# A change to a kernel

A Trainium2 kernel in raw Bass. Each change is traced through the code before it is run; then its result is given, and at the end why.

## The inputs

From the reference program:

~~~python
D_MODEL = 1024
BATCH = 1
SEQ = 1024
DEPTH = 2
DEC_BATCH = 8
DEC_SEQ = 1
PAST_LEN = 4096
PAGE_SIZE = 128
N_AB = (DEPTH + 1) // 2
N_C = DEPTH // 2
SB_HEADS = 8
SB_HEAD_DIM = 64
SB_WIDTH = SB_HEADS * SB_HEAD_DIM
SB_BLOCK = 128
SB_LOGIT_BIAS_INIT = -8.0
GDN_HEADS = 4
GDN_DK = 128
GDN_DV = 128
GDN_WIDTH = GDN_HEADS * GDN_DV
GDN_CONV_DIM = GDN_HEADS * (2 * GDN_DK + GDN_DV)
CONV_W = 4
GDN_CHUNK = 64
AB_SIZES = (SB_WIDTH, SB_WIDTH, SB_WIDTH, SB_WIDTH, GDN_CONV_DIM, GDN_WIDTH, GDN_HEADS, GDN_HEADS)
AB_IN = 4 * SB_WIDTH + GDN_CONV_DIM + GDN_WIDTH + 2 * GDN_HEADS
AB_OUT = SB_WIDTH + GDN_WIDTH
RET_HEADS = 4
RET_DK = D_MODEL // RET_HEADS
RET_DV = 2 * D_MODEL // RET_HEADS
RET_WIDTH = RET_HEADS * RET_DV
RET_CHUNK = 128
ROPE_BASE = 10000.0
C_SIZES = (RET_HEADS * RET_DK, RET_HEADS * RET_DK, RET_WIDTH, RET_WIDTH)
C_IN = 2 * RET_HEADS * RET_DK + 2 * RET_WIDTH
MEM_LEN = 256
XA_HEADS = 4
XA_HEAD_DIM = D_MODEL // XA_HEADS
NORM_EPS = 1e-6
~~~

The reference program's inputs, by name, type and shape:

~~~text
x_prompt: float32 [1, 1024, 1024]
x_sample: float32 [8, 1, 1024]
mem_prompt: float32 [1, 256, 1024]
cache_sb_k: float32 [1, 320, 128, 8, 64]
cache_sb_v: float32 [1, 320, 128, 8, 64]
state_gdn: float32 [1, 8, 4, 128, 128]
state_gdn_conv: float32 [1, 8, 3, 1536]
state_ret: float32 [1, 8, 4, 256, 512]
cache_mem_k: float32 [2, 8, 256, 4, 256]
cache_mem_v: float32 [2, 8, 256, 4, 256]
page_table: int32 [8, 32]
norm_mix_g: float32 [2, 1024]
norm_xa_g: float32 [2, 1024]
w_in_ab: float32 [1, 1024, 4104]
sb_logit_bias: float32 [1, 8]
conv_w_gdn: float32 [1, 4, 1536]
gdn_a_log: float32 [1, 4]
gdn_dt_bias: float32 [1, 4]
gdn_norm_g: float32 [1, 128]
w_out_ab: float32 [1, 1024, 1024]
w_in_c: float32 [1, 1024, 6144]
ret_norm_g: float32 [1, 512]
w_out_c: float32 [1, 2048, 1024]
xa_wq: float32 [2, 1024, 1024]
xa_wk: float32 [2, 1024, 1024]
xa_wv: float32 [2, 1024, 1024]
xa_wo: float32 [2, 1024, 1024]
norm_final_g: float32 [1024]
~~~

## The kernel

This version passes the check below. Parts that the changes do not touch are left out, as marked.

~~~python
import concourse.bass as bass
import numpy as np
from concourse import mybir
from contextlib import ExitStack
from dataclasses import dataclass
D = 1024
T = 1024
S = 8
NT = T + S
MEM = 256
PAST_PAGES = 32
PAGE = 128
# ... lines 13 to 17 left out
KT = D // 128
NCH = 3
# ... lines 20 to 29 left out
C_Q, C_K, C_V, C_PLAIN, C_Z, C_TILES = 0, 8, 16, 32, 32, 48
# ... lines 31 to 56 left out
    on = (p // 32 == p % 32 // 8) & (np.arange(512)[None, :] // 64 == p % 8)
# ... lines 58 to 84 left out
class Kit:
# ... lines 86 to 95 left out
        for kt in range(KT):
            sp.dma_start(self.y[:, kt, :], src[tile0 + kt, :, 0:CH]).then_inc(self.y_in[kt], 16)
    def early_cross(self, xq, kv, kv0, mem_k, s0, layer):
        def then(sp, t, mm_done, done, stored):
# ... lines 100 to 113 left out
        return then
# ... lines 115 to 143 left out
def pair_views(k, hi, lo):
    t1 = (hi[:, 0:4, CH:2 * CH], lo[:, 0:4, CH:2 * CH])
# ... lines 146 to 152 left out
def linear(k, w, w0, n_tiles, hi, lo, funcs, out, next_weights, beside):
# ... lines 154 to 157 left out
    with ExitStack() as ctx:
        def sem(name):
            return k.semaphore(k.name(name))
# ... lines 161 to 163 left out
        t1, t2, t4 = pair_views(k, hi, lo)
        t3 = (t3_words[:, 0], t3_words[:, 1])
        b11, b21, b22 = ((m[0], m[1]) for m in ((hi[:, 0:4, 0:CH], lo[:, 0:4, 0:CH]), (hi[:, 4:8, 0:CH], lo[:, 4:8, 0:CH]),
                                                (hi[:, 4:8, CH:2 * CH], lo[:, 4:8, CH:2 * CH])))
# ... lines 168 to 180 left out
        whole = {HALF_A11: r11, HALF_A12: r12, HALF_A22: r22, HALF_S2: f2, HALF_S1: f1, HALF_S3: f3, HALF_A21: r21,
                 HALF_S4: f4}
# ... lines 183 to 200 left out
        assert funcs[0][1] is AF.Copy and funcs[1][1] is AF.Silu
# ... lines 202 to 205 left out
        def _(sp):
# ... lines 207 to 216 left out
            for i in range(P):
# ... lines 218 to 222 left out
                else:
                    sp.wait_ge(lo_done, nth[i, HALF_A21])
                    sp.wait_ge(s_done, 4 * (i + 1))
                    k.early_weights(sp, next_weights)
# ... lines 227 to 370 left out
        def _(pe):
            def product(o, ws, xs, first, final, more=False):
                for t in range(4):
                    a, b = 128 * t, 128 * t + 128
                    pe.matmul(o, ws[0][:, a:b], xs[0][:, t, :], start=first and t == 0, stop=False, skip_group_check=more)
                    pe.matmul(o, ws[0][:, a:b], xs[1][:, t, :], start=False, stop=False, skip_group_check=more)
                    last = pe.matmul(o, ws[1][:, a:b], xs[0][:, t, :], start=False, stop=final and t == 3,
                                     skip_group_check=more)
                return last
            std_top = (hi[:, 0:4, 2 * CH:NT], lo[:, 0:4, 2 * CH:NT])
            std_bottom = (hi[:, 4:8, 2 * CH:NT], lo[:, 4:8, 2 * CH:NT])
# ... lines 382 to 392 left out
                if i:
                    pe.wait_ge(out21, i)
                else:
                    pe.wait_ge(t4_lo, 1)
                product(D_, a22, t4, True, True).then_inc(mm_done, 1)
                pe.wait_ge(copy_done, i + 1)
                product(A, a12, b21, False, True, more=True).then_inc(mm_done, 1)
                pe.wait_ge(lo_done, nth[i, HALF_S2])
                if i:
                    pe.wait_ge(u3_done, i)
                product(B, s2, t2, True, True).then_inc(mm_done, 1)
                pe.wait_ge(lo_done, nth[i, HALF_S1])
                if i:
                    pe.wait_ge(out12, i)
                product(E, s1_s4, t1, True, True).then_inc(mm_done, 1)
                pe.wait_ge(lo_done, nth[i, HALF_S3])
                pe.wait_ge(u2_done, i + 1)
                if i == 0:
                    pe.wait_ge(t3_lo, 1)
                product(B, s3, t3, False, True, more=True).then_inc(mm_done, 1)
                pe.wait_ge(lo_done, nth[i, HALF_A21])
                if i:
                    pe.wait_ge(out_std1, i)
                product(F1, a21, std_top, True, False)
                product(F1, a22, std_bottom, False, True).then_inc(mm_done, 1)
                pe.wait_ge(lo_done, nth[i, HALF_S4])
                pe.wait_ge(out22, i + 1)
                product(E, s1_s4, b22, False, True, more=True).then_inc(mm_done, 1)
        for u in range(2):
            k.raw_n[u] += n_tiles // 2
@dataclass
class Pass:
    w: object
    w0: int
# ... lines 427 to 433 stand in the diff
    RAW = 2
    PASS = NCH * KT
    N = PASS * len(passes)
    LOADS = [p for p in passes if p.load]
    R = len(LOADS)
    RES = PASS * R
    SQ0 = RES - PASS
    NORMED = final is not None or R < len(passes)
    RATE = 2 if final else 1
    END = N + (KT if final else 3)
    gain, g_col = (final[0:2] if final else passes[-1].norm or (None, 0))
    with ExitStack() as ctx:
        def sb(name, shape, dt=f32):
            return ctx.enter_context(nc.sbuf_tensor(k.name(name), shape, dt))
        def sem(name):
            return k.semaphore(k.name(name))
        raw, loaded, w_seen = k.raw, k.raw_in, list(k.raw_n)
        y, y_in, y_seen = k.y, k.y_in, list(k.y_n)
        w_hi, w_lo = (k.w_halves[:, KT * KT * 128 * j:KT * KT * 128 * (j + 1)].rearrange("p (t n) -> p t n", t=KT)
                      for j in range(2))
        sq = sb("sq", [128, 2, CH])
        scaled_x = sb("scaled", [128, 4, CH])
# ... lines 456 to 461 stand in the diff
             "w_hi_done", "w_lo_done", "mm_done", "x_hi_done", "x_lo_done", "resid_done", "sq_done", "add_done", "sum_done",
             "log_done", "r_done", "scaled_done", "n_hi_done", "n_lo_done", "out_done", "first_high", "first_low"))
        def cols(c):
            return slice(CH * c, CH * c + CH)
        def chunk_of(n):
            return n // KT % NCH
        def acc(n):
            return ps[:, n % BANKS, 0:CH]
        def sum_at(n):
            c = (n - SQ0) // KT - 1
            return c if NORMED and 0 <= c < NCH and (n - SQ0) % KT == (3 if n < N else 2) else None
        def norm_at(n):
            found = []
            for c in range(NCH):
                first = SQ0 + KT * (c + 1) + (4 if SQ0 + KT * (c + 1) < N else 3)
                if NORMED and first <= n < first + KT // RATE:
                    found += [(c, RATE * (n - first) + j) for j in range(RATE)]
            return found
        def weight_at(n):
            found = [m for m in (n + 2,) if 2 <= m < KT]
            for p in range(1, len(passes)):
                t = n - 1 - (PASS * p - KT)
                if 0 <= t < KT:
                    found.append(KT * p + t)
            return found
# ... lines 487 to 492 stand in the diff
            return scaled_x[:, kt % 4, :] if spill is None else k.x[:, kt, cols(c)]
        FIRST_TILE = (slice(0, 2 * 128), slice(2 * 128, KT * 128))
        def split_low(eng, m):
            eng.wait_ge(hi_done, m)
            return eng.tensor_tensor(w_lo[:, m % KT, :], raw[:, m % RAW, :], w_hi[:, m % KT, :].bitcast(f32), ALU.subtract)
        block = ctx.enter_context(nc.Block())
        @block.sync
        def _(sp):
            def weights(m):
                if m >= RAW:
                    sp.wait_ge(*low(m - RAW))
                p = passes[m // KT]
                sp.dma_start(raw[:, m % RAW, :], p.w[p.w0 + m % KT]).then_inc(loaded[m % RAW], 16)
            def inputs(q, kt):
                if q >= 1:
                    sp.wait_ge(x_lo_done, KT * (q - 1) + kt + 1)
                src, tile0 = LOADS[q // NCH].load
                sp.dma_start(y[:, kt, :], src[tile0 + kt, :, cols(q % NCH)]).then_inc(y_in[kt], 16)
            def store(n):
                j = n - RES
                sp.wait_ge(out_done, j + 1)
                p = passes[n // PASS]
                sp.dma_start(p.out[n % KT, :, cols(chunk_of(n))], y[:, j % 4, :]).then_inc(stored[j % 4], 16)
            def store_final(c, kt):
                sp.wait_ge(scaled_done, KT * c + kt + 1)
                sp.dma_start(final[2][kt - 1:kt + 1, :, cols(c)].rearrange("t p n -> p t n"),
                             scaled_x[:, (kt - 1) % 4:(kt - 1) % 4 + 2, :]).then_inc(stored[kt // 2 % 2], 16)
            if not ready:
                for kt in range(KT):
                    inputs(0, kt)
            for n in range(END):
                at = load_at(n)
                if at:
# ... lines 526 to 531 stand in the diff
                    m = n - 2
                    sp.wait_ge(resid_done, m + 1)
                    sp.dma_start(spill[m % KT, :, cols(chunk_of(m))], k.x[:, m % KT, cols(chunk_of(m))]
                                 ).then_inc(spilled[chunk_of(m)], 16)
                if next_weights and n == N - KT + 2:
                    sp.wait_ge(*low(KT * len(passes) - 1))
                    k.early_weights(sp, next_weights)
                if then and N - KT < n <= N:
                    then(sp, n - 1 - (N - KT), mm_done, n, stored)
                if final:
                    for c, kt in norm_at(n):
                        if kt % 2:
                            store_final(c, kt)
            if final:
                for u in range(2):
                    sp.wait_ge(stored[u], 16 * NCH * KT // 4)
            elif R < len(passes):
                for u in range(4):
                    sp.wait_ge(stored[u], 16 * (N - RES) // 4)
        @block.scalar
        def _(act):
            def high(m):
                act.wait_ge(loaded[m % RAW], 16 * (w_seen[m % RAW] + m // RAW + 1))
                if m >= KT:
                    act.wait_ge(mm_done, PASS * (m // KT) - KT + m % KT + 1)
                act.copy(w_hi[:, m % KT, :], raw[:, m % RAW, :]).then_inc(hi_done, 1)
            def input_high(q, kt):
                act.wait_ge(y_in[kt], 16 * (y_seen[kt] + q + 1))
                if q >= NCH:
                    act.wait_ge(mm_done, KT * (q - NCH) + KT)
                act.copy(hi[:, kt, cols(q % NCH)], y[:, kt, :]).then_inc(x_hi_done, 1)
            def square(n):
                j, t = n - SQ0, n % KT
                add = (KT - 1) * (j // KT) + t - 1
                act.wait_ge(resid_done, n + 1)
                if t and add >= 2:
                    act.wait_ge(add_done, add - 1)
                act.activation(sq[:, add % 2, :] if t else k.sumsq[:, cols(chunk_of(n))], k.x[:, t, cols(chunk_of(n))],
# ... lines 570 to 578 left out
            def normed_high(c, kt):
                act.wait_ge(scaled_done, KT * c + kt + 1)
                act.copy(hi[:, kt, cols(c)], normed(c, kt)).then_inc(n_hi_done, 1)
            def term_high(j, free):
                act.wait_ge(pre_done, free)
                act.wait_ge(mm_done, N - KT)
                act.copy(pair_views(k, hi, lo)[j][0], quarter(k, j, j)).then_inc(t_hi_done, 1)
# ... lines 586 to 594 left out
                input_high(0, part)
            input_high(0, 2)
            high(1)
            for kt in range(3, KT):
                input_high(0, kt)
            act.preload_act_table_set("natural_log_exp_and_others")
            for n in range(END):
                if sum_at(n) is not None:
                    inverse_root(sum_at(n))
                if RES < n <= N:
                    evacuate(n - 1)
                at = load_at(n)
                if at:
                    input_high(*at)
                for m in weight_at(n):
                    high(m)
                if SQ0 < n <= RES:
                    square(n - 1)
                if not final:
                    for c, kt in norm_at(n):
                        normed_high(c, kt)
                if spill is not None and n == N - 7:
                    term_high(1, 3)
                    term_high(0, 1)
        @block.gpsimd
        def _(pool):
            for m in range(1, KT * len(passes)):
                split_low(pool, m).then_inc(lo_done, 1)
        @block.vector
        def _(dve):
            def input_low(q, kt):
                dve.wait_ge(x_hi_done, KT * q + kt + 1)
                c = q % NCH
                dve.tensor_tensor(lo[:, kt, cols(c)], y[:, kt, :], hi[:, kt, cols(c)].bitcast(f32),
# ... lines 629 to 634 stand in the diff
                j, t = n - SQ0, n % KT
                add = (KT - 1) * (j // KT) + t - 1
                dve.wait_ge(sq_done, j + 1)
                if add:
                    dve.wait_ge(add_done, add)
                s = k.sumsq[:, cols(chunk_of(n))]
                dve.tensor_tensor(s, s, sq[:, add % 2, :], ALU.add).then_inc(add_done, 1)
            def scaled(c, kt):
                done = KT * c + kt
                dve.wait_ge(r_done, c + 1)
                if spill is not None:
                    dve.wait_ge(spilled[c], 16 * KT)
                if done >= 4 and final:
                    dve.wait_ge(stored[kt // 2 % 2], 16 * (done // 4))
                if done >= 4 and not final and spill is None:
                    dve.wait_ge(n_lo_done, done - 3)
                dve.scalar_tensor_tensor(normed(c, kt), k.x[:, kt, cols(c)], gain[:, g_col + kt:g_col + kt + 1],
                                         rstd[:, c % 2, :], ALU.mult, ALU.mult).then_inc(scaled_done, 1)
            def normed_low(c, kt):
                dve.wait_ge(n_hi_done, KT * c + kt + 1)
                dve.tensor_tensor(lo[:, kt, cols(c)], normed(c, kt), hi[:, kt, cols(c)].bitcast(f32),
                                  ALU.subtract).then_inc(n_lo_done, 1)
            def term(j):
                dst = ((0, 0), (0, 1), (1, 1), (1, 0))[j]
                a, b = (((0, 1), (0, 0)), ((1, 1), (0, 1)), ((1, 1), (0, 0)), ((1, 1), (1, 0)))[j]
                if j:
                    dve.wait_ge(pre_done, j)
                else:
                    dve.wait_ge(n_lo_done, 2 * KT)
                dve.tensor_tensor(quarter(k, *dst), quarter(k, *a), quarter(k, *b), ALU.subtract).then_inc(pre_done, 1)
            def term_low(j, n):
                dve.wait_ge(t_hi_done, n)
                view = pair_views(k, hi, lo)[j]
                dve.tensor_tensor(view[1], quarter(k, j, j), view[0].bitcast(f32), ALU.subtract).then_inc(t_lo_done, 1)
# ... lines 669 to 675 left out
            for n in range(END):
# ... lines 677 to 683 left out
                if not final:
# ... lines 685 to 688 left out
                if spill is not None and N - 11 <= n < N - 7:
                    term(n - (N - 11))
            if spill is not None:
# ... lines 692 to 694 left out
        def _(pe):
# ... lines 696 to 701 left out
            def product(n, kt):
                t, c, a, b = n % KT, chunk_of(n), kt * 128, kt * 128 + 128
                h, l = hi[:, kt, cols(c)], lo[:, kt, cols(c)]
# ... lines 705 to 718 left out
            for n in range(2, END):
                if sum_at(n) is not None:
# ... lines 721 to 723 left out
                if n % PASS < KT:
                    pe.wait_ge(*low(KT * (n // PASS) + n % KT))
# ... lines 726 to 733 left out
        for u in range(RAW):
            k.raw_n[u] += KT * len(passes) // RAW
        for kt in range(KT):
# ... lines 737 to 744 left out
def sb_prompt(k, ab, og, cache_k, cache_v, keep):
# ... lines 746 to 773 left out
    with ExitStack() as ctx:
        def sb(name, shape, dt=f32):
            return ctx.enter_context(nc.sbuf_tensor(k.name(name), shape, dt))
        def sem(name):
            return k.semaphore(k.name(name))
# ... lines 779 to 797 left out
        acc_done, sum_done, a_done, av_done, og_done, stored, zeroed = (
            sem(x) for x in ("acc", "sum", "a", "av", "og", "stored", "zeroed"))
# ... lines 800 to 806 left out
        def _(sp):
# ... lines 808 to 813 left out
            def store(p):
                sp.wait_ge(og_done, 2 * p + 2)
                sp.dma_start(og[p][:, 0:T], gated[:, :]).then_inc(stored, 16)
# ... lines 817 to 846 left out
            sp.dma_start(og[0:4, :, T:NT].rearrange("t p n -> p t n"), s_gated[:, :, :]).then_inc(s_stored, 16)
# ... lines 848 to 1148 left out
def head(k, x_t, mem_t, tables, w_ab, w_mem, gains, g_col, hi, lo, ab, mem_kv, keep):
# ... lines 1150 to 1156 left out
    with ExitStack() as ctx:
        def sb(name, shape, dt=f32):
            return ctx.enter_context(nc.sbuf_tensor(k.name(name), shape, dt))
        def sem(name):
            return k.semaphore(k.name(name))
# ... lines 1162 to 1214 left out
        def _(act):
# ... lines 1216 to 1239 left out
            for n in range(N):
# ... lines 1241 to 1246 left out
                if NORM_AT <= n < NORM_AT + KT:
                    kt = n - NORM_AT
                    act.wait_ge(y_done, kt + 1)
                    act.copy(hi[:, kt, :], x[:, kt, :]).then_inc(x_hi_done, 1)
                evacuate(n)
        @block.vector
        def _(dve):
# ... lines 1254 to 1257 left out
            def scaled(kt):
                dve.scalar_tensor_tensor(x[:, kt, :], x[:, kt, :], gains[:, g_col + kt:g_col + kt + 1], rstd[:, :],
                                         ALU.mult, ALU.mult).then_inc(y_done, 1)
            def low_input(kt):
                dve.wait_ge(x_hi_done, kt + 1)
                dve.tensor_tensor(lo[:, kt, :], x[:, kt, :], hi[:, kt, :].bitcast(f32),
# ... lines 1264 to 1287 left out
        def _(pe):
            pe.wait_ge(mem_lo_done, 1)
            for n in range(N):
                kind, t = HEAD_ORDER[n]
                pe.wait_ge(lo_done, n + 1)
                if same_bank(n) is not None:
# ... lines 1294 to 1297 left out
                mov, chunks, width = ((m_hi, m_lo), 1, MEM) if kind == "mem" else ((hi, lo), NCH, CH)
# ... lines 1299 to 1323 left out
def sample_buffers(k, ctx):
    nc, f32 = k.nc, k.f32
    def sb(name, shape, dt=f32):
        return ctx.enter_context(nc.sbuf_tensor(k.name(name), shape, dt))
# ... lines 1328 to 1339 left out
def weave(k, w_ab, hi, lo, ab, cache_k, cache_v, page_table, bias, keep):
# ... lines 1341 to 1350 left out
    with ExitStack() as ctx:
        def sb(name, shape, dt=f32):
            return ctx.enter_context(nc.sbuf_tensor(k.name(name), shape, dt))
        def sem(name):
            return k.semaphore(k.name(name))
# ... lines 1356 to 1565 left out
        def _(pe):
# ... lines 1567 to 1583 left out
            def chunk(n, c):
# ... lines 1585 to 1589 left out
                for kt in range(KT):
                    x, y = kt * 128, kt * 128 + 128
                    h, l = hi[:, kt, c * CH:c * CH + CH], lo[:, kt, c * CH:c * CH + CH]
# ... lines 1593 to 1635 left out
def gdn_front(k, ab, conv, conv_w, conv_buf, conv_s, a_log, dt_bias, beta, cols, gs, gc_rows):
# ... lines 1637 to 1640 left out
    with ExitStack() as ctx:
        def sb(name, shape):
            return ctx.enter_context(nc.sbuf_tensor(k.name(name), shape, f32))
        def sem(name):
            return k.semaphore(k.name(name))
# ... lines 1646 to 1655 left out
        w_in, small_in, zeroed, diag_done, chain, conv_done, pe_conv_done, chain_s, tail_done = (
            sem(n) for n in ("w_in", "small_in", "zeroed", "diag", "chain", "conv", "pe_conv", "chain_s", "tail"))
# ... lines 1658 to 1680 left out
        order = [m for pair in zip(range(NQK // GROUP), range(NQK // GROUP, N // GROUP)) for m in pair]
# ... lines 1682 to 1769 left out
        def _(dve):
# ... lines 1771 to 1827 left out
            for t in range(NQK):
# ... lines 1829 to 1832 left out
                dve.tensor_scalar(a, x[:, t, 0:T], w[:, t, 0:1], None, ALU.mult).then_inc(chain, 1)
                for j in range(1, TAPS):
                    dve.wait_ge(chain, (TAPS - 1) * t + j)
                    dve.scalar_tensor_tensor(a, x[:, t, j:j + T], w[:, t, j:j + 1], a, ALU.mult,
                                             ALU.add).then_inc(chain if j < TAPS - 1 else conv_done, 1)
# ... lines 1838 to 1898 left out
def gdn(k, ab, conv, conv_ends, og, gains, a_log, dt_bias, state_in, state_p, state_s, copies, next_weights):
    nc, ALU, AF, f32, ps = k.nc, k.ALU, k.AF, k.f32, k.ps
    NG = NCK * GH
    with ExitStack() as ctx:
        def sb(name, shape):
            return ctx.enter_context(nc.sbuf_tensor(k.name(name), shape, f32))
        beta = sb("beta", [128, NCK + 1, GH])
        cols = sb("cols", [128, 4, NG])
        gs = sb("gs", [128, 2, GH * S])
        with nc.sbuf_tensor(k.name("gc_rows"), [128, NG, 128], f32) as gc_rows:
            gdn_front(k, ab, conv, *conv_ends, a_log, dt_bias, beta, cols, gs, gc_rows)
            gdn_delta(k, conv, og, gains, ab, beta, cols, gs, gc_rows, state_in, state_p, state_s, copies, next_weights)
def gdn_delta(k, conv, og, gains, ab, beta, cols, gs, gc_rows, state_in, state_p, state_s, copies, next_weights):
# ... lines 1912 to 1917 left out
    with ExitStack() as ctx:
        def sb(name, shape):
            return ctx.enter_context(nc.sbuf_tensor(k.name(name), shape, f32))
        def sem(name):
            return k.semaphore(k.name(name))
# ... lines 1923 to 1933 left out
            sem(n) for n in ("kt", "vt", "kbed", "kd", "vbd", "w", "u", "wc", "uc", "er", "qe"))
# ... lines 1935 to 1996 left out
        def _(sp):
            def load(dst, j, i, landed):
# ... lines 1999 to 2003 left out
            def load_states(h):
                sp.dma_start(st[:, h], state_in[:, h].rearrange("s p n -> p s n")).then_inc(st_in[h], 16)
            def store_out(c):
                sp.wait_ge(out_done, c + 1)
                sp.dma_start(og[GH:2 * GH, :, CHUNK * c:CHUNK * c + width(c)].rearrange("t p n -> p t n"),
# ... lines 2009 to 2011 left out
            def store_states(h):
                sp.wait_ge(st_done, 2 * h + 2)
                sp.dma_start(state_s[:, h].rearrange("s p n -> p s n"), st[:, h]).then_inc(st_stored, 16)
            load(kk, 1, 0, loaded)
            load(q, 0, 0, loaded)
            load(v, 2, 0, v_in)
# ... lines 2018 to 2024 left out
            k.early_weights(sp, next_weights)
            for h in range(2, GH):
                load_states(h)
            for i in range(NI):
                a = 2 * i - 2
                if i + 1 < NI:
                    sp.wait_ge(kt_done, i + 1)
                    sp.wait_ge(qk_done, i + 1)
                    load(kk, 1, i + 1, loaded)
                    sp.wait_ge(qe_done, i + 1)
                    load(q, 0, i + 1, loaded)
# ... lines 2036 to 2042 left out
                if i + 1 < NI:
                    sp.wait_ge(vt_done, i + 1)
                    load(v, 2, i + 1, v_in)
# ... lines 2046 to 2050 left out
            sp.dma_start(state_p, s[:, NCK % 2]).then_inc(p_stored, 16)
# ... lines 2052 to 2059 left out
        def _(dve):
# ... lines 2061 to 2099 left out
            def normed(c):
# ... lines 2101 to 2109 left out
                dve.scalar_tensor_tensor(out[:, c % 2, :, 0:w], y[:, :, 0:w], gains[:, G_GDN:G_GDN + 1],
# ... lines 2111 to 2468 left out
def cross_attend(k, xq, kv, kv0, mem_k, mem_v, s0, og, layer):
# ... lines 2470 to 2483 left out
    with ExitStack() as ctx:
        def sb(name, shape):
            return ctx.enter_context(nc.sbuf_tensor(k.name(name), shape, f32))
        def sem(name):
            return k.semaphore(k.name(name))
# ... lines 2489 to 2516 left out
        def _(sp):
# ... lines 2518 to 2532 left out
            def store(n):
                sp.wait_ge(oc_done, n + 1)
                sp.dma_start(og[2 * (n // PER):2 * (n // PER) + 2, :, BT * (n % PER):BT * (n % PER) + BT]
# ... lines 2536 to 2549 left out
            k.early_inputs(sp, og, 0)
            store(NBATCH - 1)
            sp.wait_ge(so_done, 1)
            sp.dma_start(og[0:KT, :, T:NT].rearrange("t p n -> p t n"), so[:, :, :]).then_inc(so_stored, 16)
# ... lines 2554 to 2755 left out
            act.copy(so[:, :, :].rearrange("p f s -> p (f s)"), ps[:, 7, 0:KT * S]).then_inc(so_done, 1)
def rotary_tiles(k):
    rope, x, *qk = (k.w_words[:, 2 * NT * j:2 * NT * (j + 1)].rearrange("p (t n) -> p t n", t=2) for j in range(6))
    return rope, x, k.w_words[:, 12 * NT:13 * NT].rearrange("p (t n) -> p t n", t=2), qk
def rotate_part(k, pool, i, n, cs, x, t, dst, parts, rotated):
    ALU = k.ALU
    half, z = i // 2 % 2, slice(NT // 2 * (i % 2), NT // 2 * (i % 2 + 1))
    a, b, op = ((0, 1, ALU.subtract), (1, 0, ALU.add))[half]
    if n:
        pool.wait_ge(rotated, n)
    pool.tensor_tensor(t[:, 0], x[:, a, z], cs[:, 0, z], ALU.mult).then_inc(parts, 1)
    pool.tensor_tensor(t[:, 1], x[:, b, z], cs[:, 1, z], ALU.mult).then_inc(parts, 1)
    pool.wait_ge(parts, 2 * n + 2)
    pool.tensor_tensor(dst[:, half, z], t[:, 0], t[:, 1], op).then_inc(rotated, 1)
def first_rotation(k, pool, stored, cc, rope, tiles):
    cs, x, t, qk = tiles
    table, x_in, parts, rotated = (k.semaphore(k.name(n)) for n in ("table", "rot_in", "rot_products", "rotated"))
    def load(j):
        pool.dma_start(x[:, :, :], cc[(C_Q, C_K)[j]:(C_Q, C_K)[j] + 2].rearrange("t p n -> p t n")).then_inc(x_in, 16)
    def part(n):
        if n % 4 == 0:
            pool.wait_ge(x_in, 16 * (n // 4 + 1))
        rotate_part(k, pool, n % 4, n, cs, x, t, qk[n // 4], parts, rotated)
    def later(i):
        if i == 1:
            pool.wait_ge(table, 16)
        if 1 <= i <= 8:
            part(i - 1)
        if i == 4:
            for st in stored:
                pool.wait_ge(st, 16)
            pool.wait_ge(rotated, 4)
            load(1)
    pool.dma_start(cs[:, :, :], rope).then_inc(table, 16)
# ... lines 2790 to 2796 stand in the diff
    DV = 4
    NV, NG, NSL = 3, 3, 2
    assert NCK == S
    cs, x, t, qk = tiles
    items = []
    for g in range(1, G + 1):
        items.append((g, ("o", g - 1)))
        if g % NCK == 2 and g > NCK:
            items.append((g, ("s", g // NCK - 1)))
    items.append((G + 1, ("s", RH - 1)))
    index = {item: i for i, (_, item) in enumerate(items)}
    def items_at(g):
        return [item for at, item in items if at == g]
    def items_until(g):
        return sum(at <= g for at, _ in items)
    with ExitStack() as ctx:
        def sb(name, shape, dt=f32):
            return ctx.enter_context(nc.sbuf_tensor(k.name(name), shape, dt))
        def sem(name):
            return k.semaphore(k.name(name))
        def word(a, n):
            return k.w_words[:, 13 * NT + a:13 * NT + a + n]
        kz, qx = (word(512 * j, 512).rearrange("p (u t n) -> p u t n", u=2, t=2) for j in range(2))
        inner = word(1024, 256).rearrange("p (u n) -> p u n", u=2)
        so = word(1280, 1024).rearrange("p (s n) -> p s n", s=S)
        sq2, sq1 = (word(2304 + 256 * j, 256).rearrange("p (u n) -> p u n", u=2) for j in range(2))
        so_all = word(2816, DV * S).rearrange("p (s d) -> p d s", d=DV)
        rc = sb("ret_c", [128, RH, RETC_W])
        vt = sb("ret_vt", [128, NV, DV, 128])
        v = sb("ret_v", [128, 2, 512])
        s = sb("ret_s", [128, 2, 2, 512])
        gate, gate_s = sb("ret_gate", [128, NG, DV, 128]), sb("ret_gate_s", [128, RH, DV, S])
        sq, gr, out = (sb(n, [128, 2, DV, 128]) for n in ("ret_sq", "ret_gr", "ret_out"))
        r = sb("ret_r", [128, 2, 128])
        vs, ks = sb("rs_v", [128, RH, DV, S]), sb("rs_k", [128, 2, 2, S])
        sel = sb("rs_sel", [128, 2, S, 128], k.f32r)
        v_hi, v_lo = sb("rs_v_hi", [128, 512], k.f32r), sb("rs_v_lo", [128, 512], k.f32r)
        qz = sb("rs_q_blocks", [128, 2, 2, S, 32])
        old = sb("rs_old", [128, NSL, 2, 512])
        new = sb("rs_new", [128, 2, 2, 512])
        c_in, vs_in, gate_s_in, p_stored = sem("c_in"), sem("vs_in"), sem("gate_s_in"), sem("p_stored")
        v_in, gate_in, old_in = ([sem(f"{n}{u}") for u in range(m)] for n, m in (("v_in", NV), ("gate_in", NG), ("old", NSL)))
        out_stored, new_stored = ([sem(f"{n}{u}") for u in range(2)] for n in ("out_st", "new_st"))
        i_done, in_done, kt_done, kz_done, vt_done, v_done, qx_done, o_done, ds_done, s_done = (
            sem(n) for n in ("i", "inner", "kt", "kz", "vt", "v", "qx", "o", "ds", "s"))
        sq_done, sq2_done, sq1_done, ss_done, log_done, r_done, gr_done, out_done = (
            sem(n) for n in ("sq", "sq2", "sq1", "ss", "log", "r", "gr", "out"))
        rows_done, scaled, new_done, so_done, so_rows_done, all_done, all_copied = (
            sem(n) for n in ("rows", "scaled", "new", "so", "so_rows", "so_all", "so_copied"))
# ... lines 2846 to 2852 stand in the diff
        def k_of(h):
            return qk[2 * (h % 2) + 1]
        def at(g):
            return g // NCK, g % NCK, slice(CHUNK * (g % NCK), CHUNK * (g % NCK) + CHUNK)
        def width(item):
            return CHUNK if item[0] == "o" else S
        def source(item):
            return ps[:, 3 + item[1] % 2, :].rearrange("p (d n) -> p d n", d=DV) if item[0] == "o" else so_all
        block = ctx.enter_context(nc.Block())
        @block.sync
        def _(sp):
            def values(g):
                h, c, cols = at(g)
                if g >= NV:
                    sp.wait_ge(vt_done, g - NV + 1)
                sp.dma_start(vt[:, g % NV], cc[C_V + 4 * h:C_V + 4 * h + 4, :, cols].rearrange("t p n -> p t n")
                             ).then_inc(v_in[g % NV], 16)
            def gates(g):
                h, c, cols = at(g)
                if g >= NG:
                    sp.wait_ge(gr_done, index["o", g - NG] + 1)
                sp.dma_start(gate[:, g % NG], cc[C_Z + 4 * h:C_Z + 4 * h + 4, :, cols].rearrange("t p n -> p t n")
                             ).then_inc(gate_in[g % NG], 16)
            def state(g):
                h, c, cols = at(g)
                if g >= NSL:
                    sp.wait_ge(scaled, g - NSL + 1)
                sp.dma_start(old[:, g % NSL], state_in[c, h].rearrange("t p n -> p t n")).then_inc(old_in[g % NSL], 16)
            def store_state(g):
                h, c, cols = at(g)
                sp.wait_ge(new_done, 2 * g + 2)
                sp.dma_start(state_s[c, h].rearrange("t p n -> p t n"), new[:, g % 2]).then_inc(new_stored[g % 2], 16)
            def store_out(item):
                i = index[item]
                h, a = (item[1] // NCK, CHUNK * (item[1] % NCK)) if item[0] == "o" else (item[1], T)
                sp.wait_ge(out_done, i + 1)
                sp.dma_start(og[4 * h:4 * h + 4, :, a:a + width(item)].rearrange("t p n -> p t n"),
                             out[:, i % 2, :, 0:width(item)]).then_inc(out_stored[i % 2], 16)
            values(0)
            sp.dma_start(vs[:, :, :, :], cc[C_V:C_V + 4 * RH, :, T:NT].rearrange("(h t) p n -> p h t n", h=RH)).then_inc(vs_in, 16)
            sp.dma_start(rc[:, :, :], ret_const.rearrange("h p n -> p h n")).then_inc(c_in, 16)
            state(0)
            values(1)
            gates(0)
            state(1)
            gates(1)
            values(2)
            sp.dma_start(gate_s[:, :, :, :], cc[C_Z:C_Z + 4 * RH, :, T:NT].rearrange("(h t) p n -> p h t n", h=RH)
                         ).then_inc(gate_s_in, 16)
            for g in range(G):
                if g + NV < G:
                    values(g + NV)
                if g + NSL < G:
# ... lines 2906 to 2913 stand in the diff
                    k.early_inputs(sp, og, 0)
                store_state(g)
                for item in items_at(g):
                    store_out(item)
                if g % NCK == NCK - 1:
                    sp.wait_ge(s_done, 2 * g + 2)
                    sp.dma_start(state_p[g // NCK].rearrange("t p n -> p t n"), s[:, (g + 1) % 2]).then_inc(p_stored, 16)
# ... lines 2921 to 2927 stand in the diff
        @block.tensor
        def _(pe):
            def sample_values():
                pe.wait_ge(vs_in, 16)
                for h in range(RH):
                    for d in range(DV):
                        last = pe.matmul(ps[32 * h:32 * h + S, 7, 128 * d:128 * d + 128], vs[:, h, d, :], k.c("ident"), start=True,
                                         stop=True)
                last.then_inc(vr_done, 1)
            def rows(g):
                h, c, cols = at(g)
                if g == 0:
                    pe.wait_ge(vr_hi_done, RH)
                    pe.wait_ge(vr_lo_done, RH)
                if c == 0:
                    pe.wait_ge(sel_done, h + 1)
                if g >= 1:
                    pe.wait_ge(new_done, 2 * g)
                pe.matmul(ps[:, 7, :], sel[:, h % 2, c, :], v_hi[:, :], start=True, stop=False)
                pe.matmul(ps[:, 7, :], sel[:, h % 2, c, :], v_lo[:, :], start=False, stop=True).then_inc(rows_done, 1)
            def sample_out(g):
                h, c, cols = at(g)
                pe.wait_ge(new_done, 2 * g + 2)
                pe.wait_ge(in_done, min(g + 3, G))
                if g >= 1:
                    pe.wait_ge(so_rows_done, g)
                if c == 0:
                    pe.wait_ge(qz_done, h + 1)
                for d in range(DV):
                    for j in range(2):
                        last = pe.matmul(ps[32 * d:32 * d + 32, 0, SO:SO + 128], qz[:, h % 2, j, c, :],
                                         new[:, g % 2, j, 128 * d:128 * d + 128], start=(j == 0), stop=(j == 1))
                last.then_inc(so_done, 1)
            def samples_by_feature(h):
# ... lines 2962 to 3053 left out
        def _(dve):
# ... lines 3055 to 3112 left out
            def gated_out(item):
# ... lines 3114 to 3117 left out
                for d in range(DV):
                    gc = G_RET + d
                    last = dve.scalar_tensor_tensor(out[:, i % 2, d, 0:w], source(item)[:, d, :], gains[:, gc:gc + 1],
# ... lines 3121 to 3232 left out
        def _(pool):
# ... lines 3234 to 3245 left out
            def load(h, j):
# ... lines 3247 to 3250 left out
                pool.dma_start(x[:, :, :], cc[t0:t0 + 2].rearrange("t p n -> p t n")).then_inc(x_in, 16)
            load(1, 0)
            for g in range(G):
# ... lines 3254 to 3256 left out
                if h < RH:
                    for i in ROTATE_AT[g % NCK]:
# ... lines 3259 to 3265 left out
                        if i == 3:
                            load(h, 1)
                        if i == 7 and h + 1 < RH:
                            load(h + 1, 0)
            for item in items_at(G) + items_at(G + 1):
                scaled_gate(item)
INPUTS = ["x_t", "mem_t", "consts", "sb_mask", "rope", "ret_const", "w_ab", "w_oab", "w_c", "w_oc", "w_xq", "w_xo",
          "w_mem", "gains", "conv_w", "sb_bias", "a_log", "dt_bias", "page_table", "cache_k", "cache_v", "gdn_state",
          "gdn_conv", "ret_state", "mem_k", "mem_v"]
OUTPUTS = {
# ... lines 3276 to 3278 left out
    "ret_p": (RH, 2, 128, 512), "ret_s": (S, RH, 2, 128, 512),
    "mem_kv_t": (32, 128, MEM),
}
G_MIX, G_XA, G_FINAL, G_GDN, G_RET, G_W = 0, 16, 32, 40, 41, 45
def trunk_program(nc, ins, outs, upto=99):
# ... lines 3284 to 3292 left out
    with ExitStack() as ctx:
        def scratch(n, shape):
            return nc.dram_tensor(n, shape, f32, kind="Internal").ap()
        ab = scratch("ab", (AB_TILES, 128, NT))
        cc = scratch("cc", (C_TILES, 128, NT))
        og = scratch("og", (16, 128, NT))
        xq = scratch("xq", (KT, 128, NT))
        conv = scratch("conv", (12, 128, NT))
        xs = scratch("xs", (KT, 128, NT))
# ... lines 3302 to 3304 left out
        gains = ctx.enter_context(nc.sbuf_tensor("gains_sb", [128, G_W], f32))
        k.sb_mask = sb_mask
        k.c = lambda n: consts[:, CONST[n][0]:CONST[n][1]]
        def halves(tokens):
            hi = nc.sbuf_tensor(name("in_hi"), [128, KT, tokens], k.f32r)
            lo = nc.sbuf_tensor(name("in_lo"), [128, KT, tokens], k.f32r)
            return hi, lo
        AF = k.AF
        with ExitStack() as stack:
            keep = sample_buffers(k, stack)
            a, b = halves(NT)
            with a as hi, b as lo:
                head(k, ins["x_t"], ins["mem_t"], ((gains[:, :], ins["gains"]), (consts[:, :], ins["consts"]),
                                                   (sb_mask[:, :], ins["sb_mask"])),
                     ins["w_ab"], ins["w_mem"], gains, G_MIX, hi, lo, ab, outs["mem_kv_t"], keep)
                weave(k, ins["w_ab"], hi, lo, ab, ins["cache_k"], ins["cache_v"], ins["page_table"], ins["sb_bias"], keep)
            sb_prompt(k, ab, og, ins["cache_k"], ins["cache_v"], keep)
        with nc.sbuf_tensor("residual_halves", [128, KT, NT], k.f32r) as k.x_halves:
            pass
        x = ctx.enter_context(nc.sbuf_tensor("residual", [128, KT, NT], f32))
# ... lines 3325 to 3331 left out
        gdn(k, ab, conv, (ins["conv_w"], ins["gdn_conv"], outs["conv_s"]), og, gains, ins["a_log"], ins["dt_bias"], ins["gdn_state"], outs["gdn_p"], outs["gdn_s"], [
            (x[:, :, :], ins["x_t"].rearrange("t p n -> p t n")),
            (outs["sb_k_t"], ab[AB_K:AB_K + 4]), (outs["sb_v_t"], ab[AB_V:AB_V + 4]),
            (outs["conv_p"], ab[AB_QKV:AB_QKV + 12, :, T - 3:T])], (ins["w_oab"], 0))
        if upto < 5:
            return
        with nc.sbuf_tensor("in_raw_halves", [128, KT, CH], k.f32r) as k.y_halves:
            pass
        k.y = ctx.enter_context(nc.sbuf_tensor("in_raw", [128, KT, CH], f32))
        with nc.sbuf_tensor("w_halves", [128, 2 * KT * KT * 128], k.f32r) as k.w_halves:
            pass
        k.w_words = ctx.enter_context(nc.sbuf_tensor("w_words", [128, 2 * KT * KT * 128], f32))
        def project_out(*passes, **options):
            a, b = halves(NT)
            with a as hi, b as lo:
                chain(k, passes, hi, lo, **options)
        def queries(layer):
            return Pass(ins["w_xq"], KT * layer, norm=(gains, G_XA + KT * layer), out=xq)
        def attention_next(layer):
            return {"next_weights": (ins["w_xo"], KT * layer),
                    "then": k.early_cross(xq, outs["mem_kv_t"], 16 * layer, ins["mem_k"], S * layer, layer)}
        def cross_attention(layer):
            cross_attend(k, xq, outs["mem_kv_t"], 16 * layer, ins["mem_k"], ins["mem_v"], S * layer, og, layer)
        def attended(layer):
            return Pass(ins["w_xo"], KT * layer, load=(og, 0))
        project_out(Pass(ins["w_oab"], 0, load=(og, 0)), queries(0), **attention_next(0))
        cross_attention(0)
        if upto < 6:
            return
        tiles = rotary_tiles(k)
        a, b = halves(NT)
        with a as hi, b as lo:
            chain(k, (attended(0), Pass(ins["w_c"], 0, norm=(gains, G_MIX + KT), out=cc)), hi, lo, ready=True,
                  next_weights=(ins["w_c"], KT), spill=xs)
# ... lines 3366 to 3375 stand in the diff
def weight_tiles(w):
    kk, f = w.shape
    pad = -f % 128
    if pad:
        w = np.concatenate([w, np.zeros((kk, pad), w.dtype)], axis=1)
        f += pad
    return np.ascontiguousarray(w.reshape(kk // 128, 128, f // 128, 128).transpose(2, 1, 0, 3).reshape(f // 128, 128, kk))
def to_tiles(rows):
    n, f = rows.shape
    return np.ascontiguousarray(rows.T.reshape(f // 128, 128, n))
def from_tiles(t):
    return np.ascontiguousarray(t.reshape(-1, t.shape[-1]).T)
def kernel(**inputs):
    import concourse.bacc as bacc
    from concourse.bass_utils import run_bass_kernel_spmd
    arrays = layout(inputs)
    nc = bacc.Bacc("TRN2", target_bir_lowering=False, num_devices=1)
    ins = {n: nc.dram_tensor(f"in_{n}", arrays[n].shape, mybir.dt.from_np(arrays[n].dtype), kind="ExternalInput").ap()
           for n in INPUTS}
    outs = {n: nc.dram_tensor(f"out_{n}", shape, mybir.dt.float32, kind="ExternalOutput").ap()
            for n, shape in OUTPUTS.items()}
    trunk_program(nc, ins, outs)
    r = run_bass_kernel_spmd(nc, [{f"in_{n}": arrays[n] for n in INPUTS}], core_ids=[0])
    got = {n: np.asarray(r.results[0][f"out_{n}"]) for n in OUTPUTS}
    return unpack(got)
def layout(inputs):
    i = {n: np.asarray(v) for n, v in inputs.items()}
    w = i["w_in_ab"][0]
    cuts = np.cumsum([0, 512, 512, 512, 512, 1536, 512, 4, 4])
    q, kk, v, z, qkv, gz, ga, gb = (w[:, cuts[j]:cuts[j + 1]] for j in range(8))
    gates = np.concatenate([ga, gb, np.zeros((D, 120), w.dtype)], axis=1)
    a = {}
    a["x_t"] = to_tiles(np.concatenate([i["x_prompt"][0], i["x_sample"][:, 0]], axis=0))
    a["mem_t"] = to_tiles(i["mem_prompt"][0])
# ... lines 3410 to 3413 left out
    a["ret_const"] = retention_tables()
# ... lines 3415 to 3417 left out
    a["w_oc"] = np.concatenate([weight_tiles(i["w_out_c"][0][:D]), weight_tiles(i["w_out_c"][0][D:])], axis=0)
# ... lines 3419 to 3421 left out
    cols = [i["norm_mix_g"].reshape(16, 128), i["norm_xa_g"].reshape(16, 128), i["norm_final_g"].reshape(8, 128),
            i["gdn_norm_g"].reshape(1, 128), i["ret_norm_g"].reshape(4, 128)]
    a["gains"] = np.ascontiguousarray(np.concatenate(cols, axis=0).T)
# ... lines 3425 to 3433 left out
    a["ret_state"] = i["state_ret"][0].reshape(S, RH, 2, 128, 512)
# ... lines 3435 to 3437 left out
def unpack(got):
# ... lines 3439 to 3443 left out
    return (y[:T].reshape(1, T, D), y[T:].reshape(S, 1, D),
            kv[:T].reshape(1, 1, T, SBH, SBD), vv[:T].reshape(1, 1, T, SBH, SBD),
            np.ascontiguousarray(got["gdn_p"].transpose(1, 0, 2)).reshape(1, 1, GH, 128, 128), np.ascontiguousarray(conv_p),
            got["ret_p"].reshape(1, 1, RH, 256, 512),
# ... lines 3448 to 3450 left out
            got["ret_s"].reshape(1, S, RH, 256, 512))
~~~

## The check

Each version is built for the chip and then run in the instruction-level simulator with its race detector on. The run must end, and the outputs must be finite and agree with the reference within bounds. A version can fail by a data race, a semaphore race, a deadlock, NaN or inf, wrong values, a read of memory that it has not written, or a refusal by the build. The simulator fills memory that was never written with NaN and refuses most reads of bytes that still belong to an earlier tile. The race detector takes semaphore waits and drains, with what follows from them, as order. Queue order serves between TensorE's matmuls and transposes, except in the row-tile case below; on another engine it does not order a compute instruction's write after an earlier compute instruction's read, whatever the distance. It also counts as data races, when nothing orders them, two engines on one PSUM bank and 32-partition quadrant, reads included; two matmuls from different row tiles of one tiling mode into one bank and quadrant; and two Pool instructions in which different Q7 cores both read or both write the same 16 partitions, the cores being counted from each operand's start partition. A wait on an engine's compute instruction covers its earlier compute instructions. Most reads of SBUF or PSUM bytes last written under another tensor's name are refused, padding included.

## Change 1, to the kernel above

~~~diff
--- before.py
+++ after.py
@@ -427,7 +427,7 @@
     load: tuple = None
     norm: tuple = None
     out: object = None
-def chain(k, passes, hi, lo, final=None, ready=False, next_weights=None, then=None, spill=None):
+def chain(k, passes, hi, lo, final=None, ready=False, next_weights=None, then=None, spill=None, restore=None):
     k.recycle()
     nc, ALU, AF, f32, f32r, ps = k.nc, k.ALU, k.AF, k.f32, k.f32r, k.ps
     BANKS, SUM_BANK = 6, 6
@@ -456,6 +456,7 @@
         rstd = sb("rstd", [128, 2, CH])
         stored = [sem(f"stored{u}") for u in range(4)]
         spilled = [sem(f"spilled{c}") for c in range(NCH)]
+        restored = [sem(f"restored{kt}") for kt in range(KT)]
         pre_done, t_hi_done, t_lo_done = (sem(n) for n in ("t_words", "t_hi", "t_lo"))
         (hi_done, lo_done, mm_done, x_hi_done, x_lo_done, resid_done, sq_done, add_done, sum_done, log_done, r_done, scaled_done,
          n_hi_done, n_lo_done, out_done, first_high, first_low) = (sem(n) for n in (
@@ -487,6 +488,8 @@
         def load_at(n):
             q = n // KT + 1
             return (q, n % KT) if q < NCH * R else None
+        def restore_at(n):
+            return range(4 * n, 4 * n + 4) if n < 2 else range(n + 4, n + 5) if n + 4 < PASS else ()
         def low(m):
             return (lo_done, m) if m else (first_low, 2)
         def normed(c, kt):
@@ -526,6 +529,10 @@
                     inputs(*at)
                 for m in weight_at(n):
                     weights(m)
+                if restore is not None:
+                    for m in restore_at(n):
+                        sp.dma_start(k.x[:, m % KT, cols(chunk_of(m))], restore[m % KT, :, cols(chunk_of(m))]
+                                     ).then_inc(restored[m % KT], 16)
                 if RES < n <= N:
                     store(n - 1)
                 if spill is not None and 2 <= n < RES + 2:
@@ -629,6 +636,8 @@
                                   ALU.subtract).then_inc(x_lo_done, 1)
             def resid(n):
                 dve.wait_ge(mm_done, n + 1)
+                if restore is not None and n < PASS:
+                    dve.wait_ge(restored[n % KT], 16 * (n // KT + 1))
                 x = k.x[:, n % KT, cols(chunk_of(n))]
                 dve.tensor_tensor(x, acc(n), x, ALU.add).then_inc(resid_done, 1)
             def add_squares(n):
@@ -2790,7 +2799,7 @@
     load(0)
     return later
 ROTATE_AT = ((0,), (1, 2), (3,), (4,), (5,), (6,), (7,), ())
-def retention(k, cc, og, gains, ret_const, state_in, state_p, state_s, tiles, xs):
+def retention(k, cc, og, gains, ret_const, state_in, state_p, state_s, tiles):
     k.recycle(40)
     nc, ALU, AF, f32, ps = k.nc, k.ALU, k.AF, k.f32, k.ps
     G = RH * NCK
@@ -2846,7 +2855,6 @@
         zeroed, vr_done, vr_hi_done, vr_lo_done, sel_done, ks_done, qz_done = (
             sem(n) for n in ("zeroed", "vr", "vr_hi", "vr_lo", "sel", "ks", "qz"))
         x_in, parts, rotated = sem("rot_in"), sem("rot_products"), sem("rotated")
-        residual_in = sem("residual_in")
         SO, SS, SA = 128, 256, 384
         def q_of(h):
             return qk[2 * (h % 2)]
@@ -2906,8 +2914,6 @@
                     state(g + NSL)
                 if g + 2 < G:
                     gates(g + 2)
-                if g == 2:
-                    sp.dma_start(k.x[:, :, :], xs.rearrange("t p n -> p t n")).then_inc(residual_in, 16)
                 if g == G - NCK:
                     for u in range(2):
                         sp.wait_ge(out_stored[u], 16 * sum(i % 2 == u for i in range(index["s", 1] + 1)))
@@ -2921,7 +2927,6 @@
             for item in items_at(G) + items_at(G + 1):
                 store_out(item)
             sp.wait_ge(p_stored, 16 * RH)
-            sp.wait_ge(residual_in, 16)
             for u in range(2):
                 sp.wait_ge(out_stored[u], 16 * sum(i % 2 == u for i in range(len(items))))
                 sp.wait_ge(new_stored[u], 16 * (G // 2))
@@ -3366,10 +3371,10 @@
             linear(k, ins["w_c"], KT, C_TILES - KT, hi, lo, ((C_PLAIN - KT, AF.Copy), (C_TILES - C_PLAIN, AF.Silu)),
                    cc[KT:C_TILES], (ins["w_oc"], 0),
                    lambda pool, stored: first_rotation(k, pool, stored, cc, ins["rope"], tiles))
-        retention(k, cc, og, gains, ins["ret_const"], ins["ret_state"], outs["ret_p"], outs["ret_s"], tiles, xs)
+        retention(k, cc, og, gains, ins["ret_const"], ins["ret_state"], outs["ret_p"], outs["ret_s"], tiles)
         if upto < 7:
             return
-        project_out(Pass(ins["w_oc"], 0, load=(og, 0)), Pass(ins["w_oc"], KT, load=(og, KT)), queries(1), ready=True,
+        project_out(Pass(ins["w_oc"], 0, load=(og, 0)), Pass(ins["w_oc"], KT, load=(og, KT)), queries(1), ready=True, restore=xs,
                     **attention_next(1))
         cross_attention(1)
         project_out(attended(1), final=(gains, G_FINAL, outs["y_t"]), ready=True)
~~~

### Trace

1. Hunks in order.
- `chain` gains `restore=None`.
- Eight semaphores `restored[kt]` are added.
- `restore_at(n)` maps an SP trip to tile numbers m, each a 128 x CH piece of `k.x`.
- The SP loop issues one DMA per m from `restore` (`xs`) to `k.x[:, m % KT, cols(chunk_of(m))]`, adding 16 to `restored[m % KT]`.
- `resid(n)` waits `restored[n % KT] >= 16 * (n // KT + 1)` for n < PASS.
- `retention` loses `xs`, the semaphore `residual_in`, the whole-tensor DMA at g == 2 and its final wait.
- The `w_oc` projection, which has three passes, gets `restore=xs`.

2. Removed parts. The only waits on `residual_in` went with its only increment. No printed line of `retention` other than the removed DMA touches `k.x`, and `retention` no longer takes `xs` while its call no longer passes it. The names are consistent.

3. Does the source hold the data? The earlier chain wrote `xs` by the spill DMAs, 8 per chunk on `spilled[c]`, and `scaled` waits `spilled[c]` at `16 * KT` for each c. The linear pass and the retention block follow. The source has landed before the restore reads it.

4. Name and shape. `k.x` had its bytes reused under the halves name during the linear pass (`x_halves`; `quarter` takes its slices from `k.x` itself). The restore writes them under `residual` before `resid` reads them, if each wait truly covers its own DMA. Both sides are [128, CH] fp32 with dim 0 as partitions, issued from SP without a cast, which is legal HWDGE. The added semaphores number 8; the total cannot be formed because `k.semaphore` and `recycle` are left out.

5. Run `restore_at` by hand. KT = 8, NCH = 3, PASS = 24.
- n = 0: `range(0, 4)`, tiles 0 to 3.
- n = 1: `range(4, 8)`, tiles 4 to 7.
- n = 2: the else branch, `range(n + 4, n + 5)`, is tile 6.
- n = 3: tile 7.
- n = 4: tile 8.
- n = 10: tile 14.
- n = 19: tile 23.
- n = 20: n + 4 = 24, empty.

All 24 tiles are covered, but tiles 6 and 7 are transferred twice. The first copies of both go out at n = 1.

6. Is the second copy of tile 6 ordered after the first? Between them SP runs the rest of trip 1, then at n = 2 `inputs(1, 2)`, which waits `x_lo_done >= 3`, and `weights(4)`, which waits `lo_done` at 2. Those counts come from DVE splitting og inputs and from Pool splitting weights. Neither depends on `restored`. At n = 1 and n = 2 the spill branch is off (`spill` is None), and no store runs because RES = 48. Nothing makes SP wait for the first copy. The Trainium skill's DMA page states that two DMAs through the same engine and queue are not ordered and that only the completion semaphore orders them. So two DMAs write `k.x[:, 6, cols(0)]` unordered, and likewise tile 7 from n = 1 and n = 3. They carry the same bytes, which does not remove the conflict.

7. Is the second copy ordered against `resid(6)`? The wait there is `restored[6] >= 16 * (0 + 1)` = 16. One DMA alone can meet it. By that count alone, `resid(6)` could read and overwrite `k.x[:, 6, cols(0)]` while the second copy still writes. If that copy landed after the add, it would also undo the projection. The wait on `restored[6]` does not close this.

8. Later counts on the doubled semaphores. `resid(14)` waits `restored[6] >= 32`. Two copies of tile 6 already give 32, without tile 14 (issued at n = 10). `resid(22)` waits 48, met by two copies of tile 6 plus tile 14. So by the `restored` count alone the read of tile 14 or 22 is not tied to its own transfer. Kt = 7 behaves the same with tiles 15 and 23. Values may still be correct in the simulator's timing, but this wait alone does not order the access.

9. The undoubled semaphores. Tile 0 goes out at n = 0, tile 8 at n = 4, both on `restored[0]`. At n = 4 SP waits `x_lo_done >= 5` and `lo_done` at 4. Neither is a wait on `restored[0]`. The skill's DMA page warns that two in-flight DMAs sharing one semaphore let increments of the later fill the earlier one's count. If both could be in flight, that would be a semaphore race in addition, met by a wait that executes only after `mm_done` reaches 1.

10. Other places. `square` follows `resid_done`, and its first tile is SQ0 = 24, past the restored range. `resid` for n >= 24 rereads `k.x` written by the same tile's earlier `resid`; the new wait does not apply to it. There is no deadlock: every restored count is at least what is waited for (48 for kt 0 to 5, 64 for 6 and 7), the restore DMAs add no wait of their own, and SP's waits ahead of each reach back at most to `resid` of earlier tiles.

11. Weighing. The double transfer of tiles 6 and 7 is certain on every schedule, because it is fixed by the arithmetic of `restore_at`. It is issued at trips 2 and 3, before the first `resid`, which needs all eight input halves. It conflicts with the first copy. A shared-semaphore fault would be second, met at a `resid` wait. A data race on `k.x` is the forecast, with a semaphore race on `restored` the nearest alternative.

Verdict before the run: it fails with a data race (chance of passing: 4 in 100).

### Result

The version failed with a data race.

~~~text
RaceCondition: Single-core race (core 0)
WRITE(residual) without proper synchronization with prior op WRITE(residual) that updates restored6_591 to 16, but this WRITE only waited on restored6_591 >= 0 since its last clear or decrement (24 increments before that are not counted). Both are SDMA packets (numbered per (queue, engine) ring, over the whole run, in the order their producers registered them): prior is packets on HWDGE queue of SP (qSPDynamicHW) engines 0,1,2,3,4,5,6,7,8,9,10,11,12,13,14,15 (#1121 on engine 0); current is packets on HWDGE queue of SP (qSPDynamicHW) engines 0,1,2,3,4,5,6,7,8,9,10,11,12,13,14,15 (#1125 on engin [cut]
Prior Instruction I-32134 :  SP DMACopy out=[dt.float32@residual_set+6192:[[8256, 128], [1, 344]]] in=[dt.float32@xs_set+792576:[[1032, 128], [1, 344]]] queue=qSPDynamicHW mode=Copy oob_is_err=True cce_op=AluOpType.bypass single_packet=False ant_dge_precooked=True  update:S[restored6_591]+=16
Current Instruction I-32140 :  SP DMACopy out=[dt.float32@residual_set+6192:[[8256, 128], [1, 344]]] in=[dt.float32@xs_set+792576:[[1032, 128], [1, 344]]] queue=qSPDynamicHW mode=Copy oob_is_err=True cce_op=AluOpType.bypass single_packet=False ant_dge_precooked=True  update:S[restored6_591]+=16
~~~

## Trying a fix

Steps 5 and 6 found it: `residual_set+6192` is 6 * 1032, tile 6, written by I-32134 and I-32140, both adding to `restored6_591`; the message is cut afterwards. `restore_at` needs `n + 6`. Step 9's sharing of `restored` needs a wait for `resid(m - KT)` too.

~~~diff
--- before.py
+++ after.py
@@ -490,5 +490,5 @@
             return (q, n % KT) if q < NCH * R else None
         def restore_at(n):
-            return range(4 * n, 4 * n + 4) if n < 2 else range(n + 4, n + 5) if n + 4 < PASS else ()
+            return range(4 * n, 4 * n + 4) if n < 2 else range(n + 6, n + 7) if n + 6 < PASS else ()
         def low(m):
             return (lo_done, m) if m else (first_low, 2)
@@ -532,4 +532,6 @@
                 if restore is not None:
                     for m in restore_at(n):
+                        if m >= KT:
+                            sp.wait_ge(resid_done, m - KT + 1)
                         sp.dma_start(k.x[:, m % KT, cols(chunk_of(m))], restore[m % KT, :, cols(chunk_of(m))]
                                      ).then_inc(restored[m % KT], 16)
~~~

Trips 0 and 1 issue tiles 0 to 7, trips 2 to 17 tiles 8 to 23, each once. Each later increment of `restored[kt]` follows the `resid` wait before it. The new risk is deadlock: trip n waits for `resid(n - 2)`, whose tile was issued at least six trips before or in trips 0 and 1. The spill chain already waits at the same place for the same count, so a pass is likely. Chance of passing: 91 in 100.

The patched version passed the check.

The pass confirms that both hunks together leave no race or deadlock in the simulator; the patched version was not run on a chip. It cures the double copy. The `resid_done` wait adds more order than needed, since waiting for the earlier tile's landing on `restored[m % KT]` at the same place would do, and it holds SP at each of trips 2 to 17 until `resid(n - 2)` is done. No run tested either hunk alone.

## Why change 1 failed

The Trainium skill's DMA page decides the case: a DMA's write is not ordered after an earlier DMA's write on the same queue, and a wait for the earlier one's full completion count orders them. Before the change a single DMA at g == 2 wrote `k.x`, and the block's closing wait on `residual_in` covered it.

Harm on a chip is not shown (not run). The two copies write equal bytes, but `resid(6)` waits for 16, which one copy alone or a mixture of both can supply. By that wait alone, a late second copy could overwrite the sum.

The trace in hindsight. The forecast was right. Steps 5 and 6 decided it: the branch was run by hand, and the waits between the two copies were checked. Step 11 overstates when it says the copies are issued "before the first `resid`": no printed line orders SP's trips 2 and 3 before `resid(0)`, and PE's opening lines are left out. Step 4's remark on `quarter` rests on a left-out definition. The failing run settles the write against write for tile 6. It names neither tile 7, nor the overlap with `resid` that step 7 asks about, nor the shared counts of steps 8 and 9. The patched version has none of these: there are no double copies, and tile 8 is issued after `resid(0)`, so its increment comes after the wait that must not count it.

To carry over. When a bulk load is split into per-tile DMAs by an index formula, list the formula's values across each branch boundary for repeats and gaps. Then check, for each wait on a shared semaphore, that a DMA whose increment the wait does not count is issued only after that wait, or after the increments that it does count have arrived.
